# A change to a kernel

A Trainium2 kernel in raw Bass. Each change is traced through the code before it is run; then its result is given, and at the end why.

## The inputs

From the reference program:

~~~python
D_MODEL = 1024
BATCH = 1
SEQ = 256
DEPTH = 2
RET_HEADS = 4
RET_DK = 128
RET_DV = 128
RET_CHUNK = 128
ROPE_BASE = 10000.0
RET_QK_W = RET_HEADS * RET_DK
RET_V_W = RET_HEADS * RET_DV
POOL_WINDOWS = (2, 4, 8, 16)
POOL_GROUPS = 4
POOL_GROUP_DIM = 128
POOL_W = POOL_GROUPS * POOL_GROUP_DIM
SSM_HEADS = 16
SSM_HEAD_DIM = 64
SSM_INNER = SSM_HEADS * SSM_HEAD_DIM
SSM_GROUPS = 2
SSM_STATE = 128
SSM_CONV = 4
SSM_CHUNK = 128
SSM_XBC = SSM_INNER + 2 * SSM_GROUPS * SSM_STATE
FOX_HEADS = 4
FOX_HEAD_DIM = 128
FOX_BLOCK = 128
FOX_W = FOX_HEADS * FOX_HEAD_DIM
N_BRANCH = 4
D_FF = 2816
N_SUBLAYERS = 3
RMS_EPS = 1e-6
GN_EPS = 1e-5
IN_SIZES = (RET_QK_W, RET_QK_W, RET_V_W, RET_V_W, POOL_W, SSM_INNER, SSM_XBC, SSM_HEADS, FOX_W, FOX_W, FOX_W, FOX_HEADS, N_BRANCH * D_MODEL)
IN_WIDTH = 2 * RET_QK_W + 2 * RET_V_W + POOL_W + SSM_INNER + SSM_XBC + SSM_HEADS + 3 * FOX_W + FOX_HEADS + N_BRANCH * D_MODEL
F32 = jnp.float32
_drawn_inputs = setup_inputs
def setup_inputs(seed: int = 0) -> dict:
    key = jax.random.key(seed)
    ks = jax.random.split(key, 24)
    nrm = jax.random.normal
    L, D = DEPTH, D_MODEL
    dt0 = jnp.exp(jax.random.uniform(ks[15], (L, SSM_HEADS), minval=np.log(1e-3), maxval=np.log(1e-1)))
    return {
        "x": nrm(ks[0], (BATCH, SEQ, D), F32),
        "c": nrm(ks[1], (BATCH, D), F32),
        "w_ada": nrm(ks[2], (L, D, 3 * N_SUBLAYERS * D), F32) * D ** -0.5,
        "b_ada": nrm(ks[3], (L, 3 * N_SUBLAYERS * D), F32) * 0.01,
        "norm_pre": 1.0 + 0.05 * nrm(ks[4], (L, N_SUBLAYERS, D), F32),
        "norm_post": 1.0 + 0.05 * nrm(ks[5], (L, N_SUBLAYERS, D), F32),
        "w_ffn_in": nrm(ks[6], (L, 2, D, 2 * D_FF), F32) * D ** -0.5,
        "w_ffn_out": nrm(ks[7], (L, 2, D_FF, D), F32) * D_FF ** -0.5,
        "w_in": nrm(ks[8], (L, D, IN_WIDTH), F32) * D ** -0.5,
        "b_forget": 2.0 + 0.5 * nrm(ks[9], (L, FOX_HEADS), F32),
        "pool_w": nrm(ks[10], (L, POOL_GROUPS, POOL_GROUP_DIM, POOL_GROUP_DIM), F32) * POOL_GROUP_DIM ** -0.5,
        "pool_scale": 1.0 + 0.1 * nrm(ks[11], (L, POOL_W), F32),
        "conv_w": nrm(ks[12], (L, SSM_CONV, SSM_XBC), F32) * SSM_CONV ** -0.5,
        "conv_b": nrm(ks[13], (L, SSM_XBC), F32) * 0.01,
        "dt_bias": dt0 + jnp.log(-jnp.expm1(-dt0)),
        "a_log": jnp.log(jax.random.uniform(ks[14], (L, SSM_HEADS), minval=1.0, maxval=16.0)),
        "d_skip": 1.0 + 0.1 * nrm(ks[16], (L, SSM_HEADS), F32),
        "ssm_norm": 1.0 + 0.05 * nrm(ks[17], (L, SSM_INNER), F32),
        "w_ret_out": nrm(ks[18], (L, RET_V_W, D), F32) * RET_V_W ** -0.5,
        "w_pool_out": nrm(ks[19], (L, POOL_W, D), F32) * POOL_W ** -0.5,
        "w_ssm_out": nrm(ks[20], (L, SSM_INNER, D), F32) * SSM_INNER ** -0.5,
        "w_fox_out": nrm(ks[21], (L, FOX_W, D), F32) * FOX_W ** -0.5,
        "w_out": nrm(ks[22], (L, D, D), F32) * D ** -0.5,
    }
def setup_inputs(seed=0):
    import zlib
    import numpy as np
    out = dict(_drawn_inputs(seed))
    spreads = {}
    factors = {'conv_b': 8.0, 'd_skip': 3.166, 'ssm_norm': 3.044, 'b_ada': 2.692, 'pool_scale': 2.704}
    for name, (base, spread) in spreads.items():
        noise = np.random.default_rng([zlib.crc32(name.encode()), seed]).standard_normal(out[name].shape)
        drawn = base * np.exp(spread * noise) if base else spread * noise
        out[name] = __import__('jax').numpy.asarray(drawn.astype(out[name].dtype))
    for name, factor in factors.items():
        out[name] = (out[name] * factor).astype(out[name].dtype)
    return out
~~~

## The kernel

This version passes the check below. Parts that the changes do not touch are left out, as marked.

~~~python
from contextlib import ExitStack
import numpy as np
import concourse.bass as bass
from concourse import mybir
F32 = mybir.dt.float32
F32R = mybir.dt.float32r
I32 = mybir.dt.int32
ACT = mybir.ActivationFunctionType
ALU = mybir.AluOpType
AX_X = mybir.AxisListType.X
P = 128
D = 1024
T = 256
TT = T // P
KD = D // P
DEPTH = 2
FF = 2816
KF = FF // P
HEADS = 4
SH = 16
SHD = 64
HALF = 512
RMS_EPS = 1e-6
GN_EPS = 1e-5
NEG = -1e30
SUBS = 3 * DEPTH
UNITS = KF // 2
N_IN = 4 * UNITS
N_FFN = N_IN + KF
TAIL = 6
N_RAW = 8
N_HI = 7
C_RQ, C_RK, C_RV, C_RG, C_PU, C_SZ, C_XBC, C_DT, C_FQ, C_FK, C_FV, C_FF, C_GL = (
    0, 512, 1024, 1536, 2048, 2560, 3584, 5120, 5136, 5648, 6160, 6672, 6676)
MIX = [("fv", C_FV, 4, True), ("dtff", 0, 1, True), ("pu", C_PU, 4, False)]
# ... lines 36 to 45 left out
MIX_AT = [sum(m[2] for m in MIX[:i]) for i in range(len(MIX))]
WOUT = MIX_AT[-1] + MIX[-1][2]
# ... lines 48 to 53 left out
COUNT = [N_MIX if s % 3 == 1 else N_FFN for s in range(SUBS)]
BASE = [sum(COUNT[:s]) for s in range(SUBS + 1)]
CHUNKS = BASE[SUBS]
def landings(g):
    s = max(i for i in range(SUBS) if BASE[i] <= g)
    return 2 if s % 3 == 1 and g - BASE[s] == at_unit("dtff") else 1
LANDED = [16 * sum(landings(h) for h in range(g % N_RAW, g + 1, N_RAW)) for g in range(CHUNKS)]
# ... lines 61 to 67 stand in the diff
PARTS = (1, 0, 2)
ADA_FIRST = 16
def ada_places(s):
    places = {}
    if s == 0:
        for i in range(ADA_FIRST, 24):
            places.setdefault(2 + i - ADA_FIRST, []).append((0, i))
    if s + 1 < SUBS:
        for i in range(24):
            c = int(50 + 2.1 * i) if s % 3 == 1 else int(16 + 1.75 * i) if s == 0 else 10 + 2 * i
# ... lines 78 to 86 stand in the diff
V_SSMN, V_PSC, V_CB, V_CW, V_B20, V_ALOG, V_DSK = (0, 8, 12, 24, 72, 92, 108)
V_N = 116
def constant_table():
    t = np.zeros((P, K_N), np.float32)
# ... lines 91 to 97 left out
    half = P // 2
# ... lines 99 to 114 left out
class Signal:
    def __init__(self, sem, per):
        self.sem, self.per = sem, per
    def at(self, turn, n):
        return turn * self.per + n
class Order:
    def __init__(self, eng, sem):
        self.eng, self.sem, self.n = eng, sem, 0
# ... lines 123 to 130 left out
def build(nc, x_d, c_d, w_ada, b_ada, norm_pre, norm_post, w_ffn_in, w_ffn_out, w_in, b_forget, pool_w, pool_scale,
          conv_w, conv_b, dt_bias, a_log, d_skip, ssm_norm, w_ret_out, w_pool_out, w_ssm_out, w_fox_out, w_out,
          consts_d, out_d):
    with ExitStack() as ctx:
        ctx.enter_context(nc.allow_non_contiguous_dma(reason="small per-layer vectors"))
        cursor = [(nc.sbuf_base + 63) // 64 * 64]
        def at(name, shape, dt, offset):
            return nc.alloc_sbuf_tensor_at(name, shape, dt, offset=offset)
# ... lines 139 to 143 left out
        def sb(name, shape, dt=F32):
            off = cursor[0]
            cursor[0] += nbytes(shape)
            assert cursor[0] <= nc.sbuf_usable_end, (name, cursor[0])
            return at(name, shape, dt, off), off
        def sem(name):
            return ctx.enter_context(nc.semaphore(name))
        X, _ = sb("x_res", [P, TT, D])
        Y, _ = sb("y_tok", [P, TT, D])
        HH, _ = sb("h_hi", [P, KD, T], F32R)
        HL, _ = sb("h_lo", [P, KD, T], F32R)
        RAW, raw_off = sb("w_raw", [P, N_RAW, D])
        WL = at("w_lo", [P, N_RAW, D], F32R, raw_off)
        WH, _ = sb("w_hi", [P, N_HI, D], F32R)
        KC, _ = sb("consts", [P, K_N])
        VECS, _ = sb("vectors", [P, DEPTH, V_N])
        ACC, _ = sb("ada_acc", [P, 3 * D])
        SLAB, _ = sb("ada_slab", [P, 2, D])
        AROW, _ = sb("scale_row", [P, D])
        GROW, _ = sb("gate_row", [P, D])
# ... lines 164 to 170 stand in the diff
        NP, _ = sb("newton_part", [P, TT])
        RB, _ = sb("rstd_tok", [P, TT])
        TB, _ = sb("newton_tb", [P, TT])
        RSTD, _ = sb("rstd", [P, 8])
        RSSM, _ = sb("rstd_ssm", [P, TT])
        Z20, _ = sb("z20", [P, 2, 20])
        E20, _ = sb("e20", [P, 2, 20])
        S20, _ = sb("s20", [P, 2, 20])
        Q20, _ = sb("q20", [P, 2, 20])
        R20, _ = sb("r20", [P, 2, 20])
        DTV, _ = sb("dt", [P, 2, 16])
        DA, _ = sb("da", [P, 2, 20])
        AEXP, _ = sb("a_exp", [P, 20])
        ACUM, _ = sb("a_cum", [P, 2, 20])
        MX, _ = sb("fox_max", [P, 2, HEADS])
        SUM, _ = sb("fox_sum", [P, 2, HEADS])
        RIN, _ = sb("fox_rsum", [P, 2, HEADS])
# ... lines 188 to 194 left out
        AH, _ = wk("act_hi", [P, KF, T], F32R)
        AL, _ = wk("act_lo", [P, KF, T], F32R)
        GS, _ = wk("gate_silu", [P, 2, 2, T])
        A32, _ = wk("act_full", [P, 2, 2, T])
        cursor_work[0] = work
        PSLAB, _ = wk("ada_slab_first", [P, ADA_FIRST, D])
        VROWS, _ = wk("vector_rows", [P, DEPTH, P])
        cursor_work[0] = work
        SZ, _ = wk("z_silu", [P, 8, T])
# ... lines 204 to 209 left out
        FV, _ = wk("fox_v", [P, TT, HEADS * P])
# ... lines 211 to 225 left out
        SCF = [at(f"scratch_t{b}", [P, HEADS, T], F32, scr_off + b * HEADS * 384 * 4) for b in range(2)]
# ... lines 227 to 229 left out
        PS = ctx.enter_context(nc.psum_tensor("ps", [P, 8, HALF], F32))
# ... lines 231 to 238 left out
        ones = one.to_broadcast([P, P])
        def part(n):
            return ACC[:, n * D:(n + 1) * D]
# ... lines 242 to 245 left out
        w_used = sem("w_chunk_used")
        ada_landed = [sem(f"ada_landed{s}") for s in range(2)]
        ada_first = [sem(f"ada_first_landed{s}") for s in range(ADA_FIRST)]
        ada_used = Signal(sem("ada_used"), 24)
        acc_zero = Signal(sem("ada_acc_zeroed"), 3)
        bias_landed = [Signal(sem(f"ada_bias_landed{n}"), 16) for n in range(3)]
        pre_landed = Signal(sem("pre_row_landed"), 16)
        post_landed = Signal(sem("post_row_landed"), 16)
        a_ps = Signal(sem("scale_row_in_psum"), 1)
        a_ok = Signal(sem("scale_row_ready"), 1)
        g_ps = Signal(sem("gate_row_in_psum"), 1)
        g_ok = Signal(sem("gate_row_ready"), 1)
# ... lines 258 to 265 stand in the diff
        hl_ok = Signal(sem("h_lo_ready"), 4)
        gs_ok = Signal(sem("gate_silu_ready"), UNITS)
        a32_ok = Signal(sem("act_full_ready"), UNITS)
        ah_ok = Signal(sem("act_hi_ready"), UNITS)
        al_ok = Signal(sem("act_lo_ready"), UNITS)
        fv_ok = Signal(sem("fox_v_ready"), 1)
# ... lines 272 to 281 left out
        z_ok = Signal(sem("z_abs_ready"), 1)
# ... lines 283 to 346 left out
        c_ok = sem("c_silu_ready")
        ident_landed = sem("identity_landed")
        x_landed = [sem(f"x_landed{tt}") for tt in range(TT)]
        small_landed = sem("small_inputs_landed")
        rows_landed = sem("vector_rows_landed")
        dec_landed = sem("retention_decays_landed")
# ... lines 353 to 363 left out
        def _(sp):
# ... lines 365 to 400 left out
            def ada_source(t, i):
                n, k = PARTS[i // 8], i % 8
                col = (t % 3) * 3 * D + n * D
                return w_ada[t // 3, k * P:(k + 1) * P, col:col + D]
# ... lines 405 to 409 left out
            def bias(t, n, order):
                sp.wait_ge(acc_zero.sem, acc_zero.at(t, order + 1))
                col = (t % 3) * 3 * D + n * D
                sp.dma_start(part(n)[0:1, :], b_ada[t // 3:t // 3 + 1, col:col + D]).then_inc(bias_landed[n].sem, 16)
            def pre_row(t):
                if t:
                    sp.wait_ge(f_ok.sem, f_ok.at(t - 1, 4))
                sp.dma_start(AROW[:], norm_pre[t // 3, t % 3, :].partition_broadcast(P)).then_inc(pre_landed.sem, 16)
            def post_row(t):
                if t:
                    sp.wait_ge(yg_ok.sem, yg_ok.at(t - 1, 4))
                sp.dma_start(GROW[:], norm_post[t // 3, t % 3, :].partition_broadcast(P)).then_inc(post_landed.sem, 16)
            def small_inputs():
                for l in range(DEPTH):
                    for dst, src in (
                        (VROWS[0:8, l, :], ssm_norm[l, :].rearrange("(r q) -> r q", q=P)),
                        (VROWS[8:12, l, :], pool_scale[l, :].rearrange("(r q) -> r q", q=P)),
# ... lines 427 to 433 stand in the diff
                        (VECS[:, l, V_ALOG:V_ALOG + 16], a_log[l, :].partition_broadcast(P)),
# ... lines 435 to 461 stand in the diff
                if m < 2:
# ... lines 463 to 466 left out
            for s in range(SUBS):
                l = s // 3
                for c in range(COUNT[s]):
                    chunk(BASE[s] + c + N_RAW)
                    if s + 1 < SUBS and c == 3:
# ... lines 472 to 480 stand in the diff
                        sp.dma_start(PM[:].rearrange("c (g d) -> c g d", g=HEADS),
                                     pool_w[l].rearrange("g c d -> c g d")).then_inc(pm_ok.sem, 16)
# ... lines 483 to 489 stand in the diff
        def _(pe):
            mm = pe.matmul
            def weights(g):
                pe.wait_ge(w_lo_pool if splits_on_pool(g) else w_lo, LO_COUNT[g])
                return WH[:, g % N_HI, :], WL[:, g % N_RAW, :]
            def tok(tt):
                return slice(tt * P, (tt + 1) * P)
            def ffn_in(s, c):
# ... lines 498 to 512 left out
                def halves(kk, t):
                    k = 4 * (q % 2) + kk
                    cs = slice(kk * T + t * P, kk * T + (t + 1) * P)
                    return PS[:, bank, t * T:(t + 1) * T], k, cs
                for kk, t in tiles:
                    out, k, cs = halves(kk, t)
# ... lines 519 to 522 left out
                if c == 0:
                    pe.wait_ge(hl_ok.sem, hl_ok.at(s, 3))
                    for kk, t in tiles:
                        out, k, cs = halves(kk, t)
# ... lines 527 to 553 left out
            def shifts(b, tt):
                if tt == 0:
                    pe.wait_ge(ada_used.sem, ada_used.at(b, 16))
                elif b:
                    pe.wait_ge(ysq_ok.sem, ysq_ok.at(b - 1, 4))
                for k in range(KD):
                    mm(PS[:, 2 * tt + k // 4, (k % 4) * P:(k % 4 + 1) * P], part(0)[:, k * P:(k + 1) * P], ones,
                       start=(k % 4 == 0), stop=False)
            def h_turn(b, tt):
                for half in range(2):
                    pe.wait_ge(f_ok.sem, f_ok.at(b, 2 * tt + half + 1))
                    for k in range(4 * half, 4 * half + 4):
                        ins = mm(PS[:, 2 * tt + half, (k % 4) * P:(k % 4 + 1) * P], Y[:, tt, k * P:(k + 1) * P], ident,
                                 start=False, stop=(k % 4 == 3))
                    ins.then_inc(t_ps.sem, 1)
            def scale_sums(t, bank):
                pe.wait_ge(ada_used.sem, ada_used.at(t, 8))
                for half in range(2):
# ... lines 572 to 612 stand in the diff
            def weighted(v, s, h):
                out = quad(4)[:, h, :]
                mm(out, v[:, 0, h * P:(h + 1) * P], s[:, h, 0:T], start=True, stop=False)
                return mm(out[:, P:T], v[:, 1, h * P:(h + 1) * P], s[:, h, T:384], start=False, stop=True)
# ... lines 617 to 619 left out
            def merged_turn(layer, p):
                bank = 4 if p == 0 else 0
                for k in range(4):
                    for tt in range(TT):
                        col = (k % 2) * T + tt * P
                        ins = pe.transpose(PS[:, bank + k // 2, col:col + P],
# ... lines 626 to 644 stand in the diff
                            col = tt * D + k * P
# ... lines 646 to 648 left out
                if c == 28:
# ... lines 650 to 657 left out
                    for g in range(HEADS):
                        src = PW if g % 2 == 0 else SCF[1]
# ... lines 660 to 762 left out
            def token_chunk(g, j, banks, hi, lo, kn, tts, ks, cols=HALF):
                wh, wl = weights(g)
                for kk in ks:
                    k = len(ks) * j + kk
                    cs = slice(kk * cols, (kk + 1) * cols)
                    for tt in tts:
                        out = PS[:, banks + tt, 0:cols]
                        mm(out, hi[:, k, tok(tt)], wh[:, cs], start=(k == 0), stop=False)
                        mm(out, hi[:, k, tok(tt)], wl[:, cs], start=False, stop=False)
                        ins = mm(out, lo[:, k, tok(tt)], wh[:, cs], start=False, stop=(k == kn - 1))
# ... lines 773 to 786 stand in the diff
                n_gate, n_mul, n_pool, n_sz, n_xbc = 0, 0, 0, 0, 0
                for i, (name, col, n, by_token) in enumerate(MIX):
                    if name == "fv":
                        continue
                    pair = i % 2
                    for j in range(n):
                        c = MIX_AT[i] + j
# ... lines 794 to 800 stand in the diff
                            pe.wait_ge(sig.sem, sig.at(layer, count))
                        if by_token:
                            hi, lo = HH, HL
# ... lines 804 to 807 left out
                            token_chunk(g, j, 2 * pair, hi, lo, 2 * n, (0, 1), range(2)).then_inc(w_used, 1)
                            continue
                        wh, wl = weights(g)
                        for kk in range(2):
                            k = 2 * j + kk
                            for t in range(4):
                                out = PS[:, 2 * pair + t // 2, (t % 2) * T:(t % 2 + 1) * T]
                                cs = slice(kk * HALF + t * P, kk * HALF + (t + 1) * P)
# ... lines 816 to 836 left out
                    elif name != "dtff":
                        freed[pair] = ({"pu": pu_ok, "fq": fq_ok, "fk": fk_ok, "rv": rv_ok, "rg": rg_ok}[name], 1)
                def before(k):
                    mixer_core(layer, WOUT + k)
                    if k == 0:
                        pe.wait_ge(rc_ok.sem, rc_ok.at(layer, 1))
# ... lines 843 to 856 stand in the diff
                else:
                    ffn(s)
        @block.scalar
        def _(act):
            fn = act.activation
            state = {"next": 0}
            def split_to(g):
                while state["next"] <= min(g, CHUNKS - 1):
                    n = state["next"]
                    state["next"] += 1
                    act.wait_ge(landed[n % N_RAW], LANDED[n])
                    if n >= N_HI:
                        act.wait_ge(w_used, n - N_HI + 1)
                    width = KD * 20 if landings(n) == 2 else D
                    fn(WH[:, n % N_HI, 0:width], RAW[:, n % N_RAW, 0:width], ACT.Copy).then_inc(w_hi, 1)
            def done(g):
                act.wait_ge(w_used, g)
            def y_square(b, tt):
# ... lines 875 to 882 left out
                for half in range(2):
                    if half:
                        act.wait_ge(yg_ok.sem, yg_ok.at(s, 2 * tt + 1))
# ... lines 886 to 896 stand in the diff
                    fn(HH[:, 4 * half:4 * half + 4, tt * P:(tt + 1) * P],
                       PS[:, 2 * tt + half, :].rearrange("p (k t) -> p k t", k=4), ACT.Copy).then_inc(hh_ok.sem, 1)
            def boundary(s):
                n, ts = BASE[s + 1], BASE[s + 1] - TAIL
                split_to(ts + N_HI - 1)
                y_square(s + 1, 0)
# ... lines 903 to 916 stand in the diff
                for c in range(N_FFN - TAIL):
                    g = BASE[s] + c
                    u = c // 4
                    if c % 4 == 2 and c < N_IN:
# ... lines 921 to 923 left out
                        elif s == 0:
                            act.wait_ge(ada_used.sem, ada_used.at(0, ADA_FIRST))
                        fn(GS[:, u % 2, :, :], PS[:, 2 * (u % 2), :].rearrange("p (a t) -> p a t", a=2), ACT.Silu)\
                            .then_inc(gs_ok.sem, 1)
                    if c % 4 == 1 and 1 <= u <= UNITS:
                        act.wait_ge(a32_ok.sem, a32_ok.at(f, u))
                        fn(AH[:, 2 * u - 2:2 * u, :], A32[:, (u - 1) % 2, :, :], ACT.Copy).then_inc(ah_ok.sem, 1)
                    split_to(g + 5)
                boundary(s)
            def mixer(s):
                layer = s // 3
                n_gate, n_sz, n_xbc = 0, 0, 0
                for c in range(N_MIX - TAIL):
                    g = BASE[s] + c
                    ended = [i for i, m in enumerate(MIX) if MIX_AT[i] + m[2] == c]
                    if ended:
                        i = ended[0]
                        name, col, _, _ = MIX[i]
                        pair = i % 2
                        both = PS[:, 2 * pair:2 * pair + 2, :]
# ... lines 944 to 950 stand in the diff
                            fn(dst[:], tiles, ACT.Copy).then_inc(sig.sem, 1)
                        if name == "rv":
                            done(g)
                            fn(RV[:], both, ACT.Copy).then_inc(rv_ok.sem, 1)
                        if name == "rg":
                            done(g)
                            fn(RG[:], tiles, ACT.Silu).then_inc(rg_ok.sem, 1)
                        if name == "sz":
                            done(g)
                            fn(SZ[:, 4 * n_sz:4 * n_sz + 4, :], tiles, ACT.Silu).then_inc(sz_ok.sem, 1)
# ... lines 961 to 1061 left out
        def _(dve):
            chain = Order(dve, dve_order)
            state = {"next": 0}
            def split_to(g):
                while state["next"] <= min(g, CHUNKS - 1):
                    n = state["next"]
                    state["next"] += 1
                    if splits_on_pool(n):
                        continue
                    dve.wait_ge(w_hi, n + 1)
                    width = KD * 20 if landings(n) == 2 else D
                    dve.tensor_tensor(WL[:, n % N_RAW, 0:width], RAW[:, n % N_RAW, 0:width], WH[:, n % N_HI, 0:width],
                                      ALU.subtract).then_inc(w_lo, 1)
            def done(g):
                dve.wait_ge(w_used, g)
            def ada_step(t, i):
                n, k = PARTS[i // 8], i % 8
                m = 24 * t + i
                if m < ADA_FIRST:
                    dve.wait_ge(ada_first[i], 16)
                    slab = PSLAB[:, i, :]
                else:
                    m -= ADA_FIRST
                    dve.wait_ge(ada_landed[m % 2], 16 * (m // 2 + 1))
                    slab = SLAB[:, m % 2, :]
                if k == 0:
                    dve.wait_ge(bias_landed[n].sem, bias_landed[n].at(t, 16))
                else:
                    dve.wait_ge(ada_used.sem, ada_used.at(t, i))
                dve.scalar_tensor_tensor(part(n), slab, CS[:, k:k + 1], part(n), ALU.mult, ALU.add)\
                    .then_inc(ada_used.sem, 1)
            def scale_row(t, bank):
                dve.wait_ge(a_ps.sem, a_ps.at(t, 1))
                dve.wait_ge(pre_landed.sem, pre_landed.at(t, 16))
                row = AROW[:].rearrange("p (b n) -> p b n", b=2)
                dve.scalar_tensor_tensor(row, PS[:, bank:bank + 2, :], 1.0, row, ALU.add, ALU.mult).then_inc(a_ok.sem, 1)
            def gate_row(t):
# ... lines 1099 to 1113 stand in the diff
                    dve.wait_ge(y0_ps.sem, y0_ps.at(s, 1))
                    dve.wait_ge(g_ok.sem, g_ok.at(s, 1))
                else:
                    done(BASE[s + 1])
                for half in (1, 0):
                    if half == 0:
                        dve.wait_ge(ysq_ok.sem, ysq_ok.at(s, 2 * tt + 1))
                    cs = slice(half * HALF, (half + 1) * HALF)
                    dve.tensor_tensor(Y[:, tt, cs], PS[:, 4 + 2 * tt + half, :], GROW[:, cs], ALU.mult).then_inc(yg_ok.sem, 1)
            def x_update(b, tt):
                s = b - 1
                part0 = NP[:, tt:tt + 1]
                chain(dve.tensor_scalar(part0, SY[:, 2 * tt:2 * tt + 1], -0.5 / D, -0.5 * RMS_EPS, ALU.mult, ALU.add))
                dve.wait_ge(ysq_ok.sem, ysq_ok.at(s, 2 * tt + 2))
# ... lines 1128 to 1139 stand in the diff
                for half in range(2):
                    cs = slice(half * HALF, (half + 1) * HALF)
                    dve.scalar_tensor_tensor(Y[:, tt, cs], X[:, tt, cs], RB[:, tt:tt + 1], AROW[:, cs], ALU.mult, ALU.mult)\
                        .then_inc(f_ok.sem, 1)
            def h_lo(b, tt):
                for half in range(2):
                    n = 2 * tt + half + 1
                    dve.wait_ge(hh_ok.sem, hh_ok.at(b, n))
                    hs = slice(4 * half, 4 * half + 4)
                    ts = slice(tt * P, (tt + 1) * P)
                    dve.tensor_tensor(HL[:, hs, ts], PS[:, 2 * tt + half, :].rearrange("p (k t) -> p k t", k=4),
# ... lines 1151 to 1163 stand in the diff
                x_update(b, 1)
# ... lines 1165 to 1170 stand in the diff
                places = ada_places(s)
                for c in range(N_FFN - TAIL):
                    g = BASE[s] + c
                    u = c // 4 - 1
                    if c % 4 == 0 and 0 <= u < UNITS:
                        done(g)
                        dve.wait_ge(gs_ok.sem, gs_ok.at(f, u + 1))
                        if u >= 2:
                            dve.wait_ge(al_ok.sem, al_ok.at(f, u - 1))
# ... lines 1180 to 1191 stand in the diff
                    for t, i in places.get(c, ()):
                        ada_step(t, i)
                boundary(s)
            def branch(layer, i, n):
# ... lines 1196 to 1198 left out
                src = PS[:, 2:4, :]
                out = Y[:, :, col:col + HALF]
                if name == "pool":
                    dve.tensor_tensor(out, GATE[:], src, ALU.mult).then_inc(pooled_out.sem, 1)
# ... lines 1203 to 1227 left out
            def mixer(s):
# ... lines 1229 to 1231 left out
                for c in range(N_MIX - TAIL):
                    g = BASE[s] + c
                    ended = [i for i, m in enumerate(MIX) if MIX_AT[i] + m[2] == c]
                    if ended:
                        i = ended[0]
                        name, col, _, _ = MIX[i]
                        pair = i % 2
                        tiles = quad(2 * pair)
                        if name == "dtff":
# ... lines 1241 to 1247 stand in the diff
                        if name == "xbc":
                            dve.wait_ge(tap0_ok.sem, tap0_ok.at(layer, n_xbc + 1))
# ... lines 1250 to 1269 left out
                            branch(layer, i, n_branch)
                            n_branch += 1
# ... lines 1272 to 1278 stand in the diff
                        chain(dve.tensor_scalar(S20[:], E20[:], 2.0, None, ALU.add))
                        chain(dve.reciprocal(S20[:], S20[:]))
                        chain(dve.tensor_tensor(S20[:], S20[:], E20[:], ALU.mult))
                        chain(dve.tensor_tensor(Q20[:], S20[:], S20[:], ALU.mult))
# ... lines 1283 to 1399 left out
                    if c == 91:
                        dve.wait_ge(yrh_ok.sem, yrh_ok.at(layer, 1))
                        dve.tensor_tensor(YRL[:], SCF[0][:], YRH[:], ALU.subtract).then_inc(yrl_ok.sem, 1)
# ... lines 1403 to 1408 left out
                boundary(s)
            dve.memset(ONE[:], 1.0).then_inc(one_ok, 1)
# ... lines 1411 to 1427 stand in the diff
                if s % 3 == 1:
                    mixer(s)
# ... lines 1430 to 1432 left out
        def _(pool):
            chain = Order(pool, pool_order)
            def split(g):
                if g >= CHUNKS:
                    return
                pool.wait_ge(w_hi, g + 1)
                width = KD * 20 if landings(g) == 2 else D
                pool.tensor_tensor(WL[:, g % N_RAW, 0:width], RAW[:, g % N_RAW, 0:width], WH[:, g % N_HI, 0:width],
                                   ALU.subtract).then_inc(w_lo_pool, 1)
            def zero(t, n):
                pool.memset(part(n), 0.0).then_inc(acc_zero.sem, 1)
            def cleared(s):
                if s + 1 == SUBS:
                    return
                pool.wait_ge(a_ps.sem, a_ps.at(s, 1))
# ... lines 1448 to 1450 left out
            def gate_cleared(s):
                if s + 1 == SUBS:
# ... lines 1453 to 1471 stand in the diff
                def widen(dst, src, g0, w):
                    pool.tensor_tensor(dst[:, g0:HEADS, w:T], src[:, g0:HEADS, w:T], src[:, g0:HEADS, 0:T - w], ALU.add)
                    chain(pool.tensor_copy(dst[:, g0:HEADS, 0:w], src[:, g0:HEADS, 0:w]))
# ... lines 1475 to 1496 left out
            def rotate(layer, n):
                dst = RK if n else RQ
# ... lines 1499 to 1507 left out
            def merge(layer, n):
                half = slice((n % 2) * HALF, (n % 2 + 1) * HALF)
                pool.wait_ge(gmul_ok.sem, gmul_ok.at(layer, n + 1))
                pool.tensor_tensor(Y[:, :, half], Y[:, :, half], GATE[:], ALU.add).then_inc(merged.sem, 1)
            def mixer(s):
# ... lines 1513 to 1529 left out
                squares_summed(layer)
# ... lines 1531 to 1542 stand in the diff
                else:
# ... lines 1544 to 1563 left out
~~~

## The check

Each version is built for the chip and then run in the instruction-level simulator with its race detector on. The run must end, and the outputs must be finite and agree with the reference within bounds. A version can fail by a data race, a semaphore race, a deadlock, NaN or inf, wrong values, a read of memory that it has not written, or a refusal by the build. The simulator fills memory that was never written with NaN and refuses most reads of bytes that still belong to an earlier tile.

## Change 1, to the kernel above

~~~diff
--- before.py
+++ after.py
@@ -61,7 +61,7 @@
 def splits_on_pool(g):
     s = max(i for i in range(SUBS) if BASE[i] <= g)
     c = g - BASE[s]
-    return c < 5 or (s % 3 == 1 and c in (15, 17, 19, 21, 23))
+    return s % 3 == 1 and c in (15, 17, 19, 21, 23)
 LO_COUNT = []
 for _g in range(CHUNKS):
     LO_COUNT.append(1 + sum(splits_on_pool(h) == splits_on_pool(_g) for h in range(_g)))
@@ -78,9 +78,7 @@
             places.setdefault(c, []).append((s + 1, i))
     return places
 ADA_AT = {step: (s, c) for s in range(SUBS) for c, steps in ada_places(s).items() for step in steps}
-A_SUM_FFN, A_SUM_MIX = 34, WOUT + 1
-def g_sum_at(s):
-    return 12 if s == 0 else 8
+A_SUM_FFN = 34
 K_ID, K_NEGT, K_ZERO, K_NEGF, K_T0, K_T1, K_COS, K_SIN, K_FIX, K_MEAN, K_DEC = (
     0, 128, 256, 384, 512, 640, 768, 1024, 1280, 1344, 1472)
 K_N = K_DEC + HEADS * 384
@@ -164,7 +162,7 @@
         CS, _ = sb("c_silu", [P, KD])
         ONE, _ = sb("one", [P, 2])
         SY, _ = sb("y_square_sums", [P, 2 * TT])
-        SX, _ = sb("x_square_sums", [P, TT])
+        SX, _ = sb("x_square_sums", [P, 2 * TT])
         NV, _ = sb("newton_v", [P, 8])
         NT, _ = sb("newton_t", [P, 8])
         NH, _ = sb("newton_nh", [P, TT])
@@ -258,8 +256,8 @@
         y0_ps = Signal(sem("y_first_tokens_in_psum"), 1)
         ysq_ok = Signal(sem("y_squared"), 4)
         yg_ok = Signal(sem("y_gated"), 4)
-        x_ok = Signal(sem("x_updated"), 2)
-        xsq_ok = Signal(sem("x_squared"), 2)
+        x_ok = Signal(sem("x_updated"), 4)
+        xsq_ok = Signal(sem("x_squared"), 4)
         f_ok = Signal(sem("x_normed"), 4)
         t_ps = Signal(sem("h_in_psum"), 4)
         hh_ok = Signal(sem("h_hi_ready"), 4)
@@ -427,7 +425,7 @@
                         (VROWS[12:24, l, :], conv_b[l, :].rearrange("(r q) -> r q", q=P)),
                         (VROWS[24:72, l, :], conv_w[l].rearrange("s (r q) -> (s r) q", q=P)),
                     ):
-                        sp.dma_start(dst, src).then_inc(rows_landed, 16)
+                        yield dst, src, rows_landed
                     for dst, src in (
                         (VECS[:, l, V_B20:V_B20 + 16], dt_bias[l, :].partition_broadcast(P)),
                         (VECS[:, l, V_B20 + 16:V_B20 + 20], b_forget[l, :].partition_broadcast(P)),
@@ -435,27 +433,29 @@
                         (VECS[0:64, l, V_DSK:V_DSK + 8], d_skip[l, 0:16:2].partition_broadcast(64)),
                         (VECS[64:128, l, V_DSK:V_DSK + 8], d_skip[l, 1:16:2].partition_broadcast(64)),
                     ):
-                        sp.dma_start(dst, src).then_inc(small_landed, 16)
-                sp.dma_start(KC[:, P:K_DEC], consts_d[:, P:K_DEC]).then_inc(small_landed, 16)
-                sp.dma_start(KC[:, K_DEC:K_N], consts_d[:, K_DEC:K_N]).then_inc(dec_landed, 16)
+                        yield dst, src, small_landed
+                yield KC[:, P:K_DEC], consts_d[:, P:K_DEC], small_landed
+                yield KC[:, K_DEC:K_N], consts_d[:, K_DEC:K_N], dec_landed
+            def first_slab(i):
+                sp.dma_start(PSLAB[:, i, :], ada_source(0, i)).then_inc(ada_first[i], 16)
             sp.dma_start(CS[:], c_d.rearrange("a (k p) -> p (a k)", p=P)).then_inc(c_landed, 16)
-            sp.dma_start(PSLAB[:, 0, :], ada_source(0, 0)).then_inc(ada_first[0], 16)
+            first_slab(0)
+            first_slab(8)
             for order, n in enumerate(PARTS):
                 bias(0, n, order)
             for i in range(1, 8):
-                sp.dma_start(PSLAB[:, i, :], ada_source(0, i)).then_inc(ada_first[i], 16)
-            for tt in range(TT):
-                sp.dma_start(X[:, tt, :], x_d[0, tt * P:(tt + 1) * P, :]).then_inc(x_landed[tt], 16)
-            sp.dma_start(KC[:, 0:P], consts_d[:, 0:P]).then_inc(ident_landed, 16)
-            pre_row(0)
-            for i in range(8, ADA_FIRST):
-                sp.dma_start(PSLAB[:, i, :], ada_source(0, i)).then_inc(ada_first[i], 16)
+                first_slab(i)
+                first_slab(8 + i)
+                if i == 3:
+                    for tt in range(TT):
+                        sp.dma_start(X[:, tt, :], x_d[0, tt * P:(tt + 1) * P, :]).then_inc(x_landed[tt], 16)
+                    sp.dma_start(KC[:, 0:P], consts_d[:, 0:P]).then_inc(ident_landed, 16)
+                    pre_row(0)
             for g in range(N_RAW):
                 chunk(g)
             slab(0, ADA_FIRST)
             slab(0, ADA_FIRST + 1)
-            post_row(0)
-            small_inputs()
+            later = list(small_inputs())
             asked = {}
             steps = [(0, i) for i in range(ADA_FIRST, 24)] + [(t, i) for t in range(1, SUBS) for i in range(24)]
             for m, step in enumerate(steps):
@@ -472,9 +472,12 @@
                         pre_row(s + 1)
                         bias(s + 1, 1, 0)
                         bias(s + 1, 0, 1)
-                    if s and c == 1:
+                    if c == 1:
                         post_row(s)
-                    if s + 1 < SUBS and c == g_sum_at(s) + 6:
+                    if s == 0 and c >= 4 and later:
+                        dst, src, sig = later.pop(0)
+                        sp.dma_start(dst, src).then_inc(sig, 16)
+                    if s + 1 < SUBS and c == (18 if s == 0 else 6):
                         bias(s + 1, 2, 2)
                     if s % 3 == 1 and c == 6:
                         sp.wait_ge(fv_ok.sem, fv_ok.at(l, 1))
@@ -483,7 +486,7 @@
                     for step in asked.get((s, c), ()):
                         slab(*step)
             for tt in range(TT):
-                sp.wait_ge(x_ok.sem, x_ok.at(SUBS - 1, tt + 1))
+                sp.wait_ge(x_ok.sem, x_ok.at(SUBS - 1, 2 * tt + 2))
                 sp.dma_start(out_d[0, tt * P:(tt + 1) * P, :], X[:, tt, :]).then_inc(stored, 16)
             sp.wait_ge(stored, 16 * TT)
         @block.tensor
@@ -572,41 +575,59 @@
                     cs = slice(half * HALF, (half + 1) * HALF)
                     ins = mm(PS[:, bank + half, :], ones, part(1)[:, cs], start=True, stop=True)
                 ins.then_inc(a_ps.sem, 1)
+            def first_scale_rows():
+                pe.wait_ge(bias_landed[1].sem, bias_landed[1].at(0, 16))
+                for half in range(2):
+                    cs = slice(half * HALF, (half + 1) * HALF)
+                    mm(PS[:, 4 + half, :], ones, part(1)[:, cs], start=True, stop=False)
+                for k in range(KD):
+                    pe.wait_ge(ada_first[k], 16)
+                    for half in range(2):
+                        cs = slice(half * HALF, (half + 1) * HALF)
+                        ins = mm(PS[:, 4 + half, :], CS[:, k:k + 1].to_broadcast([P, P]), PSLAB[:, k, cs],
+                                 start=False, stop=(k == KD - 1))
+                ins.then_inc(a_ps.sem, 1)
             def gate_sums(t):
                 pe.wait_ge(ada_used.sem, ada_used.at(t, 24))
                 for half in range(2):
                     cs = slice(half * HALF, (half + 1) * HALF)
-                    ins = mm(PS[:, 6 + half, :], ones, part(2)[:, cs], start=True, stop=True)
+                    ins = mm(PS[:, 4 + half, :], ones, part(2)[:, cs], start=True, stop=True)
                 ins.then_inc(g_ps.sem, 1)
+            def between(b):
+                if b == SUBS:
+                    return
+                shifts(b, 0)
+                h_turn(b, 0)
+                shifts(b, 1)
+                pe.wait_ge(yg_ok.sem, yg_ok.at(b - 1, 2))
+                gate_sums(b)
             def ffn(s):
                 f = 2 * (s // 3) + (s % 3) // 2
-                h_turn(s, 0)
                 h_turn(s, 1)
                 for c in range(N_IN):
-                    if c == g_sum_at(s):
-                        gate_sums(s)
+                    if s == 0 and c == 12:
+                        gate_sums(0)
                     if c == A_SUM_FFN and s + 1 < SUBS:
+                        pe.wait_ge(g_ok.sem, g_ok.at(s, 1))
                         scale_sums(s + 1, 4)
-                    if s == 0 and c == 20:
+                    if s == 0 and c == 40:
                         pe.wait_ge(rows_landed, 16 * N_ROWS)
-                        pe.wait_ge(g_ok.sem, g_ok.at(0, 1))
                         for l in range(DEPTH):
                             ins = pe.transpose(PS[:, 7, l * 72:(l + 1) * 72], VROWS[0:72, l, :], KC[0:72, K_ID:K_ID + 72])
                         ins.then_inc(vt_ps, 1)
                     ffn_in(s, c)
                 def before(k):
                     if k == 0:
-                        pe.wait_ge(g_ok.sem, g_ok.at(s, 1))
                         if s == 0:
                             pe.wait_ge(vt_ok, 1)
                         if s + 1 < SUBS:
                             pe.wait_ge(a_ok.sem, a_ok.at(s + 1, 1))
+                        else:
+                            pe.wait_ge(g_ok.sem, g_ok.at(s, 1))
                     if k % 2 == 0:
                         pe.wait_ge(al_ok.sem, al_ok.at(f, k // 2 + 1))
                 out_chunks(s, N_IN, KF, AH, AL, before)
-                if s + 1 < SUBS:
-                    shifts(s + 1, 0)
-                    shifts(s + 1, 1)
+                between(s + 1)
             def scores(q, k, h):
                 mm(PS[:, 4 + h, 0:T], k[:, h, 0:P], q[:, h, :], start=True, stop=True)
                 return mm(PS[:, 4 + h, T:384], k[:, h, P:T], q[:, h, P:T], start=True, stop=True)
@@ -626,19 +647,16 @@
                                            Y[:, tt, p * HALF + k * P:p * HALF + (k + 1) * P], ident)
                 ins.then_inc(mt_ps.sem, 1)
             def mixer_core(layer, c):
-                if c == 8:
-                    pe.wait_ge(z_ok.sem, z_ok.at(layer, 1))
-                    gate_sums(3 * layer + 1)
                 if c == 14:
                     if layer == 0:
                         pe.wait_ge(small_landed, 16 * N_SMALL)
-                    pe.wait_ge(fv_ok.sem, fv_ok.at(layer, 1))
+                    pe.wait_ge(g_ok.sem, g_ok.at(3 * layer + 1, 1))
                     pe.wait_ge(da_ok.sem, da_ok.at(layer, 1))
                     mm(PS[:, 4, 0:20], con(K_T0, P), DA[:, 0, :], start=True, stop=True)
                     mm(PS[:, 5, 0:20], con(K_T1, P), DA[:, 1, :], start=True, stop=True).then_inc(acum_ps.sem, 1)
                 if c == 24:
                     pe.wait_ge(acum_ok.sem, acum_ok.at(layer, 1))
-                    pe.wait_ge(g_ok.sem, g_ok.at(3 * layer + 1, 1))
+                    pe.wait_ge(fv_ok.sem, fv_ok.at(layer, 1))
                     pe.wait_ge(xbc_ok.sem, xbc_ok.at(layer, 2))
                     for k in range(8):
                         for tt in range(TT):
@@ -773,14 +791,14 @@
                 return ins
             def mixer(s):
                 layer = s // 3
-                h_turn(s, 0)
+                pe.wait_ge(yg_ok.sem, yg_ok.at(s - 1, 4))
                 pe.wait_ge(hl_ok.sem, hl_ok.at(s, 2))
                 for j in range(4):
-                    token_chunk(BASE[s] + j, j, 4, HH, HL, KD, (0,), range(2))
+                    token_chunk(BASE[s] + j, j, 6, HH, HL, KD, (0,), range(2))
                 h_turn(s, 1)
                 pe.wait_ge(hl_ok.sem, hl_ok.at(s, 4))
                 for j in range(4):
-                    token_chunk(BASE[s] + j, j, 4, HH, HL, KD, (1,), range(2)).then_inc(w_used, 1)
+                    token_chunk(BASE[s] + j, j, 6, HH, HL, KD, (1,), range(2)).then_inc(w_used, 1)
                 acts = {"ret": (YRH, YRL, yrl_ok), "pool": (YPH, YPL, ypl_ok),
                         "ssm": (YSH, YSL, ysl_ok), "fox": (YFH, YFL, yfl_ok)}
                 freed = [None, None]
@@ -794,7 +812,8 @@
                         g = BASE[s] + c
                         mixer_core(layer, c)
                         if name == "dtff":
-                            token_chunk(g, 0, 6, HH, HL, KD, (0, 1), range(KD), 20).then_inc(w_used, 1)
+                            token_chunk(g, 0, 2 * pair, HH, HL, KD, (0, 1), range(KD), 20).then_inc(w_used, 1)
+                            freed[pair] = (z_ok, 1)
                             continue
                         if j == 0 and freed[pair] is not None:
                             sig, count = freed[pair]
@@ -843,14 +862,14 @@
                     if k % 4 == 0:
                         pe.wait_ge(ml_ok.sem, ml_ok.at(layer, k // 4 + 1))
                 out_chunks(s, WOUT, KD, YSH, YSL, before)
-                if s + 1 < SUBS:
-                    shifts(s + 1, 0)
-                    shifts(s + 1, 1)
+                between(s + 1)
             pe.wait_ge(one_ok, 1)
-            scale_sums(0, 4)
+            pe.wait_ge(c_ok, 1)
+            first_scale_rows()
             shifts(0, 0)
             shifts(0, 1)
             pe.wait_ge(ident_landed, 16)
+            h_turn(0, 0)
             for s in range(SUBS):
                 if s % 3 == 1:
                     mixer(s)
@@ -886,11 +905,14 @@
                     n = 2 * tt + half
                     fn(PS[:, 2 + half, :], PS[:, 4 + n, :], ACT.Square, accum_out=SY[:, n:n + 1]).then_inc(ysq_ok.sem, 1)
             def x_square(b, tt):
-                if b:
-                    act.wait_ge(x_ok.sem, x_ok.at(b - 1, tt + 1))
-                else:
-                    act.wait_ge(x_landed[tt], 16)
-                fn(Y[:, tt, :], X[:, tt, :], ACT.Square, accum_out=SX[:, tt:tt + 1]).then_inc(xsq_ok.sem, 1)
+                for half in range(2):
+                    if b:
+                        act.wait_ge(x_ok.sem, x_ok.at(b - 1, 2 * tt + half + 1))
+                    elif half == 0:
+                        act.wait_ge(x_landed[tt], 16)
+                    n = 2 * tt + half
+                    cs = slice(half * HALF, (half + 1) * HALF)
+                    fn(Y[:, tt, cs], X[:, tt, cs], ACT.Square, accum_out=SX[:, n:n + 1]).then_inc(xsq_ok.sem, 1)
             def h_hi(b, tt):
                 for half in range(2):
                     act.wait_ge(t_ps.sem, t_ps.at(b, 2 * tt + half + 1))
@@ -903,14 +925,13 @@
                 if s + 1 == SUBS:
                     y_square(s + 1, 1)
                     return
+                split_to(ts + N_HI)
+                x_square(s + 1, 0)
                 split_to(ts + N_HI + 1)
-                x_square(s + 1, 0)
-                split_to(ts + N_HI + 2)
                 y_square(s + 1, 1)
-                split_to(ts + N_HI + 3)
                 h_hi(s + 1, 0)
                 x_square(s + 1, 1)
-                split_to(ts + N_HI + 4)
+                split_to(ts + N_HI + 2)
                 h_hi(s + 1, 1)
             def ffn(s):
                 f = 2 * (s // 3) + (s % 3) // 2
@@ -944,7 +965,7 @@
                         tiles = quad(2 * pair)
                         if name == "fv":
                             done(g)
-                            fn(FV[:], PS[:, 4:6, :], ACT.Copy).then_inc(fv_ok.sem, 1)
+                            fn(FV[:], PS[:, 6:8, :], ACT.Copy).then_inc(fv_ok.sem, 1)
                         if name in ("pu", "fq", "fk"):
                             done(g)
                             dst, sig = {"pu": (PU, pu_ok), "fq": (FQ, fq_ok), "fk": (FK, fk_ok)}[name]
@@ -1099,15 +1120,15 @@
                 dve.wait_ge(g_ps.sem, g_ps.at(t, 1))
                 dve.wait_ge(post_landed.sem, post_landed.at(t, 16))
                 row = GROW[:].rearrange("p (b n) -> p b n", b=2)
-                dve.scalar_tensor_tensor(row, PS[:, 6:8, :], 1.0 if t % 3 == 1 else 0.5, row, ALU.mult, ALU.mult)\
+                dve.scalar_tensor_tensor(row, PS[:, 4:6, :], 1.0 if t % 3 == 1 else 0.5, row, ALU.mult, ALU.mult)\
                     .then_inc(g_ok.sem, 1)
             def root(tt):
                 nh, r, t = NH[:, tt:tt + 1], RB[:, tt:tt + 1], TB[:, tt:tt + 1]
                 chain(dve.tensor_scalar(r.bitcast(I32), nh.bitcast(I32), -0.5,
                                         float(0x5f3759df - (1 << 22) - (1 << 30)), ALU.mult, ALU.add))
                 for _ in range(3):
-                    chain(dve.scalar_tensor_tensor(t, r, nh, r, ALU.mult, ALU.mult))
-                    chain(dve.scalar_tensor_tensor(r, t, 1.5, r, ALU.add, ALU.mult))
+                    chain(dve.tensor_scalar(t, r, nh, r, ALU.mult, ALU.mult))
+                    chain(dve.tensor_scalar(r, t, 1.5, r, ALU.add, ALU.mult))
             def y_gate(b, tt):
                 s = b - 1
                 if tt == 0:
@@ -1128,12 +1149,18 @@
                 chain(dve.scalar_tensor_tensor(NH[:, tt:tt + 1], SY[:, 2 * tt + 1:2 * tt + 2], -0.5 / D, part0,
                                                ALU.mult, ALU.add))
                 root(tt)
-                dve.wait_ge(yg_ok.sem, yg_ok.at(s, 2 * tt + 2))
-                dve.scalar_tensor_tensor(X[:, tt, :], Y[:, tt, :], RB[:, tt:tt + 1], X[:, tt, :], ALU.mult, ALU.add)\
-                    .then_inc(x_ok.sem, 1)
+                for half in range(2):
+                    dve.wait_ge(yg_ok.sem, yg_ok.at(s, 2 * tt + 2 - half))
+                    cs = slice(half * HALF, (half + 1) * HALF)
+                    dve.scalar_tensor_tensor(X[:, tt, cs], Y[:, tt, cs], RB[:, tt:tt + 1], X[:, tt, cs], ALU.mult, ALU.add)\
+                        .then_inc(x_ok.sem, 1)
             def x_root(b, tt):
-                dve.wait_ge(xsq_ok.sem, xsq_ok.at(b, tt + 1))
-                chain(dve.tensor_scalar(NH[:, tt:tt + 1], SX[:, tt:tt + 1], -0.5 / D, -0.5 * RMS_EPS, ALU.mult, ALU.add))
+                part0 = NP[:, tt:tt + 1]
+                dve.wait_ge(xsq_ok.sem, xsq_ok.at(b, 2 * tt + 1))
+                chain(dve.tensor_scalar(part0, SX[:, 2 * tt:2 * tt + 1], -0.5 / D, -0.5 * RMS_EPS, ALU.mult, ALU.add))
+                dve.wait_ge(xsq_ok.sem, xsq_ok.at(b, 2 * tt + 2))
+                chain(dve.scalar_tensor_tensor(NH[:, tt:tt + 1], SX[:, 2 * tt + 1:2 * tt + 2], -0.5 / D, part0,
+                                               ALU.mult, ALU.add))
                 root(tt)
             def x_norm(b, tt):
                 dve.wait_ge(a_ok.sem, a_ok.at(b, 1))
@@ -1151,13 +1178,14 @@
                                       HH[:, hs, ts], ALU.subtract).then_inc(hl_ok.sem, 1)
             def boundary(s):
                 b = s + 1
-                split_to(BASE[b] - 1)
+                split_to(BASE[b])
                 y_gate(b, 0)
                 x_update(b, 0)
                 if b == SUBS:
                     y_gate(b, 1)
                     x_update(b, 1)
                     return
+                split_to(BASE[b] + 1)
                 x_root(b, 0)
                 x_norm(b, 0)
                 y_gate(b, 1)
@@ -1165,6 +1193,8 @@
                 h_lo(b, 0)
                 x_root(b, 1)
                 x_norm(b, 1)
+                if b % 3 == 1:
+                    split_to(BASE[b] + 3)
                 h_lo(b, 1)
             def ffn(s):
                 f = 2 * (s // 3) + (s % 3) // 2
@@ -1180,12 +1210,16 @@
                         dve.tensor_tensor(A32[:, u % 2, :, :], GS[:, u % 2, :, :],
                                           PS[:, 2 * (u % 2) + 1, :].rearrange("p (a t) -> p a t", a=2), ALU.mult)\
                             .then_inc(a32_ok.sem, 1)
+                    if c % 4 == 2 and 0 <= u < UNITS:
+                        dve.wait_ge(ah_ok.sem, ah_ok.at(f, u + 1))
+                        dve.tensor_tensor(AL[:, 2 * u:2 * u + 2, :], A32[:, u % 2, :, :], AH[:, 2 * u:2 * u + 2, :],
+                                          ALU.subtract).then_inc(al_ok.sem, 1)
                     split_to(g + 4)
-                    if c == g_sum_at(s) + 1:
+                    if c == (13 if s == 0 else 3):
                         gate_row(s)
                     if c == A_SUM_FFN + 1 and s + 1 < SUBS:
                         scale_row(s + 1, 4)
-                    if s == 0 and c == 21:
+                    if s == 0 and c == 41:
                         dve.wait_ge(vt_ps, 1)
                         dve.tensor_copy(VECS[:, :, 0:72], PS[:, 7, 0:144].rearrange("p (l v) -> p l v", l=DEPTH))\
                             .then_inc(vt_ok, 1)
@@ -1241,7 +1275,7 @@
                             done(g)
                             if layer == 0:
                                 dve.wait_ge(small_landed, 16 * N_SMALL)
-                            chain(dve.tensor_tensor(Z20[:], PS[:, 6:8, 0:20],
+                            chain(dve.tensor_tensor(Z20[:], PS[:, 2:4, 0:20],
                                                     vec(layer, V_B20, 20).unsqueeze(1).to_broadcast([P, 2, 20]), ALU.add))
                             chain(dve.tensor_scalar(Z20[:, :, 0:16], Z20[:, :, 0:16], -1.0, None, ALU.mult))
                             dve.scalar_tensor_tensor(E20[:], Z20[:], -1.0, Z20[:], ALU.mult, ALU.max).then_inc(z_ok.sem, 1)
@@ -1272,7 +1306,7 @@
                     split_to(g + 4)
                     for t, i in places.get(c, ()):
                         ada_step(t, i)
-                    if c == 9:
+                    if c == 3:
                         gate_row(s)
                     if c == 7:
                         dve.wait_ge(e_ok.sem, e_ok.at(layer, 1))
@@ -1411,17 +1445,17 @@
             dve.memset(AEXP[:, 16:20], 1.0).then_inc(zero_ok, 1)
             dve.wait_ge(zero_ok, 1)
             dve.wait_ge(c_ok, 1)
-            for i in range(8):
+            dve.sem_inc(ada_used.sem, 8)
+            for i in range(8, 12):
                 ada_step(0, i)
             x_root(0, 0)
             x_root(0, 1)
-            for i in range(8, 11):
+            for i in range(12, ADA_FIRST):
                 ada_step(0, i)
             scale_row(0, 4)
             x_norm(0, 0)
             x_norm(0, 1)
-            for i in range(11, ADA_FIRST):
-                ada_step(0, i)
+            split_to(0)
             h_lo(0, 0)
             h_lo(0, 1)
             for s in range(SUBS):
@@ -1453,19 +1487,9 @@
                     return
                 pool.wait_ge(g_ps.sem, g_ps.at(s, 1))
                 zero(s + 1, 2)
-            def act_lo(f, u):
-                pool.wait_ge(ah_ok.sem, ah_ok.at(f, u + 1))
-                pool.tensor_tensor(AL[:, 2 * u:2 * u + 2, :], A32[:, u % 2, :, :], AH[:, 2 * u:2 * u + 2, :], ALU.subtract)\
-                    .then_inc(al_ok.sem, 1)
             def ffn(s):
-                f = 2 * (s // 3) + (s % 3) // 2
                 cleared(s)
-                for u in range(UNITS):
-                    act_lo(f, u)
-                    if u == 2:
-                        gate_cleared(s)
-                for c in range(5):
-                    split(BASE[s + 1] + c)
+                gate_cleared(s)
             def pool_windows(layer):
                 W2 = SCF[1]
                 pool.wait_ge(pu_ok.sem, pu_ok.at(layer, 1))
@@ -1531,12 +1555,8 @@
                 rotate(layer, 1)
                 for n in range(5):
                     merge(layer, n)
-                for c in range(5):
-                    split(BASE[s + 1] + c)
             for t, n in enumerate(PARTS):
                 zero(0, n)
-            for c in range(5):
-                split(c)
             for s in range(SUBS):
                 if s % 3 == 1:
                     mixer(s)
~~~

### Trace

1. Hunks in order.
 - `splits_on_pool` loses `c < 5`; `A_SUM_MIX` and `g_sum_at` go. `SX` becomes [P, 4]; `x_ok`, `xsq_ok` count 4 per boundary.
 - SP: small loads become a generator drained one per `c`; first slabs are interleaved; `post_row`, `bias(s+1,2,2)` move.
 - PE: `first_scale_rows`, gate sums in banks 4,5, `between(b)`, g_ok/fv_ok waits moved, fv in banks 6,7, dtff in banks 2,3.
 - ACT: x squares by halves, boundary splits shifted, FV copied from 6:8.
 - DVE: gate row from 4:6, `root` with tensor_scalar, x update by halves, AL moved here, `sem_inc(ada_used, 8)`.
 - Pool: AL and the first-five splits go.

2. Splits. Are any chunks left without an owner? DVE skips only mixer c 15,17,19,21,23; every old pool loop over `c in range(5)` is removed. LO_COUNT is rebuilt by the same predicate. Initially DVE does chunk 0 by `split_to(0)`, then 1..4 at c=0. Closed for the printed owners; the Pool mixer's five remaining splits are in left-out lines.

3. FFN boundary, BASE[b]=66, ts=60. ACT splits to 66 (w_used >= 60), then `y_square(0)`, 67 (>=61), `x_square(0)`, 68, `y_square(1)`, `h_hi(0)`, `x_square(1)`, 69, `h_hi(1)`. DVE `split_to(66)` needs w_hi 67, given before y_square(0). DVE `split_to(67)` stands after x_update(b,0); ACT gives it before `x_square(0)`, needing only PE's tail, whose low parts already exist. For a mixer next, DVE `split_to(69)` follows x_norm(b,1); ACT splits 69 after x_square(1), which waits x_ok 3, already given by DVE. PE's mixer reads chunks 0..3 for tt=0 before h_turn(s,1), and ACT's 69 precedes h_hi(1). No cycle.

4. `between(b)`: shifts(b,0) writes banks 0,1; h_turn(b,0) waits f_ok 1,2, from x_norm(b,0); ACT h_hi(0) follows y_square(1), which needs only the tail's completion. shifts(b,1) waits ysq 4 because the squares write banks 2,3. Could gate_sums in banks 4,5 overtake y readers? yg_ok 2 covers both DVE reads. The ACT read of bank 5 is ysq 2, but PE has waited ysq 4. ada_used 24 is met: last steps come at c=56 (FFN) or c=98 (mixer). Ordered.

5. Can Pool clear part(0) while shifts(b,1) still reads it? `cleared(s)` shows the a_ps wait, and its next three lines are left out. Formerly any t_ps count implied both shifts; now t_ps 1 and 2 come before shifts(b,1), while 3 and 4 come after. The threshold is not printed. This stays an unverified dependency.

6. Gate row reading banks 4:6 at c=3. post_row(s) is issued at SP c=1, waits yg 4, and its preceding chunk needs only early PE progress while DVE has split ahead. PE's next use of banks 4,5 in FFN is scale_sums at c=34 with a g_ok wait; the last FFN waits g_ok in `before(0)`; the mixer waits g_ok at c=14. For s=0, gate_sums runs at c=12 after ada_used 24 (steps at c 2..9), DVE reads at 13, and a_ok(0) precedes by f_ok. Closed.

7. Mixer banks. fv in 6,7: PE waits yg 4, and ysq 4 came earlier. ACT copies 6:8; fv_ok is awaited at c=24, and the c=14 block writes only banks 4,5. dtff in 2,3: hl_ok 4 frees them from h_hi/h_lo; z_ok, put on the DVE chain after the PSUM read, is stored in `freed[1]` and awaited by the next pair-1 group. The removed g_ok/z_ok waits at c=8 belonged to banks 6,7.

8. `first_scale_rows`: CS is fp32, waited through c_ok; PSLAB k through ada_first[k]; part(1) holds zero plus bias row, through bias_landed[1], which followed acc_zero. Bias matmul start=True over each whole bank, eight accumulations, stop at k=7. The sum is c·W plus bias in every row, as the DVE accumulation then ones gave. PSLAB reuse: GS lies at byte 45056 of the work area, slab 11, with ACT waiting ada_used 16; AH over slabs 0..5 comes after a32_ok, which follows w_used increments later than these matmuls. The Trainium skill's TensorE page says matmuls complete in program order, so this closes.

9. ada_used: 8 by sem_inc, then steps 8..15 raise it to 16; step 9 waits 9. Step 8 has k=0 and waits bias_landed[0]. PE shifts waits 16, and DVE reaches it before scale_row waits a_ps. No loop, and the old total of 24 is preserved.

10. x halves. y_gate emits half 1 first (yg 2tt+1), then half 0 (2tt+2). x_update half 0 waits 2tt+2, half 1 waits 2tt+1. ACT squares each half after x_ok 2tt+half+1, so it overwrites only the consumed half of Y. SP stores after x_ok 2 and 4. x_root sums both SX columns with epsilon once.

11. `root`: (r·nh)·r and (t+1.5)·r are unchanged; nh and r are [P,1] fp32, which the VectorE page allows as two pointer scalars of one dtype. chain stays on each.

12. AL on DVE: unit u's A32 at c=4u+4, ACT's AH at 4u+5, AL at 4u+6; u=10 gives 44, 45, 46, under 60. A32 slot u%2 is rewritten at u+2 after AL u. PE waits al_ok by unit. SBUF operands share quadrant 0.

13. Small loads: two layers plus two constants drain from c=4 in roughly twenty steps, before PE's c=40 rows wait. VROWS starts at 65536, above A32's end at 53248. Bank 7 has no other s=0 user then; DVE copies at c=41, and `vt_ok` guards out_chunks.

14. SP's mixer bias at c=6 waits for Pool's third zero, whose place is left out. g_ps(s) exists already, and chunks through 14 are issued, so nothing printed makes a cycle. No printed use of A_SUM_MIX remains.

15. Weighing: no printed line gives a certain fault. The riskiest change with a complete proof is gate_sums over y banks 4,5, closed by yg 2 and ysq 4. The residual risk is part(0)'s clear in step 5, a race if its hidden threshold is below 3. The forecast is a pass with that reservation.

Verdict before the run: it passes the check (chance of passing: 68 in 100).

### Result

The version passed the check.

## Why change 1 passed

A near version deadlocked:

~~~text
DeadlockException: Deadlock detected!
simulate(): machine quiescent with 53 timeline(s) still parked — deadlock:
  core 0 I-12367: parked on SemWait { wait: SyncWait { sync_type: semaphore, id: 147, ant_name: Some("h_in_psum"), wait_mode: sem_ge_imm, wait_value: Some(7), wait_reg: None }, receive_overhead_ns: 8 }
  core 0 I-14631: parked on SemWait { wait: SyncWait { sync_type: semaphore, id: 148, ant_name: Some("h_hi_ready"), wait_mode: sem_ge_imm, wait_value: Some(7), wait_reg: None }, receive_overhead_ns: 7 }
[cut]
~~~

From that version to this one:

~~~diff
--- before.py
+++ after.py
@@ -1194,4 +1194,6 @@
                 x_root(b, 1)
                 x_norm(b, 1)
+                if b % 3 == 1:
+                    split_to(BASE[b] + 3)
                 h_lo(b, 1)
             def ffn(s):
~~~

The easiest place to break is the boundary into a mixer, b = 1 or 4. The mixer's `for j in range(4)` loop reads `weights(g)` for four chunks before `h_turn(s, 1)`. The change took the first five splits from Pool, so DVE must make the low parts of those four chunks before it blocks in `h_lo(b, 1)`.

At b = 1, BASE[1] = 66. `split_to(BASE[b])` and `split_to(BASE[b] + 1)` cover 66 and 67, and `split_to(BASE[b] + 3)` adds 68 and 69. ACT supplies the high parts through `split_to(ts + N_HI + 2)` = 69, ahead of `h_hi(s + 1, 1)`.

The near version lacks the third DVE split. Its message gives `h_in_psum` 7 and `h_hi_ready` 7, which are `t_ps.at(1, 3)` and `hh_ok.at(1, 3)`. ACT waits for the turn and DVE waits for ACT. PE's wait is in the cut part, but is likely `w_lo` for chunk 68. That split comes only after `h_lo(1, 1)`, so the circle closes.

The old Pool splits had prevented it. FFN boundaries need no such line, because `ffn` runs `h_turn(s, 1)` before any weights. The rule comes from the code's queue order and waits, and the message confirms the two waits it names. A chip run of the near version is not run.

The trace in hindsight. The forecast was right, and step 3 decided it: it placed chunk 69's split before the turn that PE makes after four chunks. Step 3's "which waits x_ok 3" is incomplete: `x_square` waits x_ok 3 and then 4 for tt = 1, both given by `x_update(b, 1)`. Step 4's "needs only the tail's completion" is false: half 1 of `y_square(1)` waits yg_ok 3, given by DVE's `y_gate(b, 1)` before its split to 69, so no cycle follows. Step 7's "removed g_ok/z_ok waits at c=8" is wrong about g_ok: only the z_ok wait stood at c = 8, and the g_ok wait stood at c = 24 and moved to c = 14; its bank argument is unaffected. Steps 2, 5 and 14 rested on left-out Pool lines. The pass settles for the simulator the doubt over clearing part(0) and the bias wait at c = 6. Step 15 named the gate sums riskiest, though the near version broke at step 3's place.

To carry over. When weight splits move from a separate engine onto one that also serves a layer boundary, count the chunks the matmul queue consumes before its next turn. Check that each is split before the splitting engine waits on that turn's result.
